# A change to a kernel

A Trainium2 kernel in raw Bass. Each change is traced through the code before it is run; then its result is given, and at the end why.

## The inputs

From the reference program:

~~~python
D_MODEL = 1024
BATCH = 1
SEQ = 512
DEPTH = 1
HEAD_DIM = 64
NSA_HEADS = 8
NSA_KV_GROUPS = 2
NSA_GROUP_SIZE = NSA_HEADS // NSA_KV_GROUPS
CMP_BLOCK = 32
CMP_STRIDE = 16
CMP_HIDDEN = 128
SEL_BLOCK = 64
SEL_TOP_N = 16
WINDOW = 512
Q_BLOCK = 128
FORCE_BONUS = 1.0e4
ROPE_THETA = 500000.0
ROPE_DIM = HEAD_DIM // 4
SGU_GROUPS = 4
SGU_CHUNK = 128
SGU_WIDTH = 512
SGU_GROUP_DIM = SGU_WIDTH // SGU_GROUPS
FFN_HIDDEN = -(-(8 * D_MODEL) // (3 * 256)) * 256
Q_WIDTH = NSA_HEADS * HEAD_DIM
KV_WIDTH = NSA_KV_GROUPS * HEAD_DIM
NSA_GATE_WIDTH = 3 * NSA_HEADS
MERGE_GATE_WIDTH = 2 * D_MODEL
IN_PROJ_WIDTH = Q_WIDTH + 6 * KV_WIDTH + NSA_GATE_WIDTH + 2 * SGU_WIDTH + MERGE_GATE_WIDTH
DEEPNORM_ALPHA = (2.0 * DEPTH) ** 0.25
DEEPNORM_BETA = (8.0 * DEPTH) ** -0.25
LN_EPS = 1e-5
NEG_INF = -1e30
kernel_name = "nsa_gmlp_hybrid_deepnorm"
~~~

The reference program's inputs, by name, type and shape:

~~~text
x: float32 [1, 512, 1024]
positions: int32 [1, 512]
w_in: float32 [1, 1024, 4376]
pe_ck: float32 [1, 32, 64]
w_ck1: float32 [1, 2048, 128]
w_ck2: float32 [1, 128, 64]
pe_cv: float32 [1, 32, 64]
w_cv1: float32 [1, 2048, 128]
w_cv2: float32 [1, 128, 64]
ln_sgu_g: float32 [1, 512]
ln_sgu_b: float32 [1, 512]
w_spatial: float32 [1, 4, 128, 128]
b_spatial: float32 [1, 4, 128]
w_branch_nsa: float32 [1, 512, 1024]
w_branch_sgu: float32 [1, 512, 1024]
w_out: float32 [1, 1024, 1024]
ln1_g: float32 [1, 1024]
ln1_b: float32 [1, 1024]
w_ffn_gate: float32 [1, 1024, 2816]
w_ffn_up: float32 [1, 1024, 2816]
w_ffn_down: float32 [1, 2816, 1024]
ln2_g: float32 [1, 1024]
ln2_b: float32 [1, 1024]
~~~

## The kernel

This version passes the check below. Parts that the changes do not touch are left out, as marked.

~~~python
def build_layer(nc, T):
    import math
    from contextlib import ExitStack
    import numpy as np
    import concourse.bass as bass
    from concourse import mybir
    fp32 = mybir.dt.float32
    f32r = mybir.dt.float32r
    i32 = mybir.dt.int32
    ALU = mybir.AluOpType
    ACT = mybir.ActivationFunctionType
    AX = mybir.AxisListType
    ds = bass.ds
    P = 128
    SEQ, D = T["x"].shape[1:]
    MT = SEQ // P
    KD = D // P
    DH = 64
    G, R = 2, 4
    PAIRS = R
    NCB = 31
    NB = 32
# ... lines 23 to 40 left out
    N_MERGE = 2 * D // 256
    U_BRANCH = U_FILL0 + N_MERGE - 2
    U_OUT = U_BRANCH + 4
    U_FFN = U_OUT + 4
    U_DOWN = U_FFN + FT
    U_SEVEN = U_FFN + 4
    N_SEVEN = FT - 4
    N_DOWN = FT // 2
    TILE_ORDER = (0, 1, 3, 2)
# ... lines 50 to 71 left out
    with ExitStack() as ctx:
        def sb(name, shape, dt, scope=ctx):
            return scope.enter_context(nc.sbuf_tensor(name, shape, dt))
        def sem(name):
            return ctx.enter_context(nc.semaphore(name))
# ... lines 77 to 81 left out
        stage = (stage0, stage1)
# ... lines 83 to 132 left out
        rinv = sb("rinv", [P, 2, G], fp32, first)
        vstat = sb("vstat", [P, MT, 6], fp32, first)
        vmv = sb("vmv", [P, MT, 2], fp32, first)
        vrs = sb("vrs", [P, 4, MT], fp32, first)
        first.close()
        second = ExitStack()
        hid_sg = sb("hid_sg", [P, 2, SEQ], fp32, second)
        y = sb("y", [P, MT, D], fp32, second)
        lng = sb("lng", [P, 2, D], fp32, second)
        lnb = sb("lnb", [P, 2, D], fp32, second)
        stat = sb("stat", [P, MT, 2, 6], fp32, second)
# ... lines 144 to 149 stand in the diff
        second_h = sb("second_h", [P, 2048], f32r, early)
        second_l = sb("second_l", [P, 2048], f32r, early)
        first_h = sb("first_h", [P, 2048], f32r, early)
        first_l = sb("first_l", [P, 2048], f32r, early)
        early.close()
        fact = sb("fact", [P, FT, SEQ], fp32, second)
        second.close()
        raw = arena[:, :].rearrange("p (c m n) -> p c m n", c=5, m=MT)
        q_raw, kva, v_raw, u_raw = raw[:, 0], raw[:, 1], raw[:, 2], raw[:, 4]
        kvb = arena[:, 6144:6144 + MT * N_KVB].rearrange("p (m n) -> p m n", m=MT)
        kvb_end = 6144 + MT * N_KVB
# ... lines 161 to 177 left out
        pch, pcl = [vz_pc[:, 512 + 2 * P * i:512 + 2 * P * (i + 1)] for i in range(2)]
        def pair_parts(t, bank):
            return [(t[DH * a:DH * a + DH, P * a:P * a + P], bank[DH * a:DH * a + DH, 0:P]) for a in range(2)]
# ... lines 181 to 189 left out
        def each_head(src):
            return src.rearrange("p (g k n) -> p g k n", g=G, k=1).broadcast_to([P, G, PAIRS, NB])
# ... lines 192 to 198 left out
        hth = ath[:, :].rearrange("p (k s) -> p k s", k=KD)
        htl = atl[:, :].rearrange("p (k s) -> p k s", k=KD)
        late_h, late_l = ath[:, 0:2048], atl[:, 0:2048]
        def raw_quads(b, ks, f):
            return stage[b][:, :].rearrange("p (k n) -> p k n", k=8)[:, ks, P * f:P * f + P]
# ... lines 204 to 217 left out
        ps = ctx.enter_context(nc.psum_tensor("ps", [P, 8, 512], fp32))
        PT0, O0, M0 = 2, 4, 6
        def ring(t, slot):
            return t[slot][:, :] if t is stage else t[:, slot, :]
# ... lines 222 to 230 left out
        def arrived(u):
            if u < U_FILL0:
                return u % 2, 32 * (u // 2)
            if u <= U_BRANCH:
                return 0, 32 * (U_FILL0 // 2 - 1) + 32 * (u - U_FILL0 + 1)
            return u % 2, 32 * (u // 2) + LATE[u % 2]
        def late_count(u, slot):
            return 16 * (u - slot) + LATE[slot]
        w_arrived = [sem("w_arrived0"), sem("w_arrived1")]
        w_hi, w_lo, w_used = sem("w_hi"), sem("w_lo"), sem("w_used")
# ... lines 241 to 269 left out
        s_done, s_max, s_exp, rinv_ok = sem("s_done"), sem("s_max"), sem("s_exp"), sem("rinv_ok")
        p_ok = [sem("p_ok0"), sem("p_ok1")]
        pt_done, pt_hi, pt_lo = sem("pt_done"), sem("pt_hi"), sem("pt_lo")
        ct_done, ct_hi, ct_lo = sem("ct_done"), sem("ct_hi"), sem("ct_lo")
        pv_done, o_hi, o_lo = sem("pv_done"), sem("o_hi"), sem("o_lo")
        o_top, o_end, vz_zero, vs_ok = sem("o_top"), sem("o_end"), sem("vz_zero"), sem("vs_ok")
        st_done, st_hi, st_lo = sem("st_done"), sem("st_hi"), sem("st_lo")
        sig_ok = sem("sig_ok")
        br_done, br_prod = sem("br_done"), sem("br_prod")
        mg_ok, mg_hi, mg_lo = sem("mg_ok"), sem("mg_hi"), sem("mg_lo")
        x2_arrived, ln_arrived = sem("x2_arrived"), sem("ln_arrived")
        var_ok, sq_ok = sem("var_ok"), sem("sq_ok")
        h_ok = [sem("h_ok0"), sem("h_ok1")]
        ht_done, ht_hi, ht_lo = sem("ht_done"), sem("ht_hi"), sem("ht_lo")
        ffn_half, silu_ok, fact_ok = sem("ffn_half"), sem("silu_ok"), sem("fact_ok")
        t_raw, t_hi, t_lo = sem("t_raw"), sem("t_hi"), sem("t_lo")
        mix_s1, mix_s2, mix_s3, mix_s4 = [sem(f"mix_s{k}") for k in range(1, 5)]
        quad_hi, quad_lo = sem("quad_hi"), sem("quad_lo")
# ... lines 288 to 293 stand in the diff
        STEPS = [(qt, g, pr, br) for qt in TILE_ORDER for g in range(G) for pr in range(2) for br in range(3)]
        N_STEPS = len(STEPS)
        SOFT_STEPS = [a for a in range(N_STEPS) if STEPS[a][3] < 2]
# ... lines 297 to 302 stand in the diff
        share = [FILL_SHARE[STEPS[i][0] if i < N_STEPS else -1] * FILL_BRANCH[i % 3] for i in range(N_STEPS + 3)]
        FILL_AT = [FILL_FIRST + round((PIECES - FILL_FIRST) * sum(share[:i]) / sum(share)) for i in range(N_STEPS + 4)]
        def fills_done(i):
            return FILL_AT[i] // KD
        QUARTERS = [[] for _ in range(N_STEPS + 3)]
        for v in range(N_FILL - 1):
            end = next(i for i in range(N_STEPS + 3) if fills_done(i + 1) >= 2 * v + 2)
            for quarter in range(4):
                at = end - end % 3 + 2 + 3 * (quarter // 2)
                QUARTERS[min(at, N_STEPS + 2)].append((U_FILL0 + v + 2, quarter))
        class Steps:
            def __init__(self, eng, s):
# ... lines 315 to 322 left out
        def _(sp):
            def load(u, slot, parts, lo=None):
                sp.wait_ge(w_lo, u - 1 if lo is None else lo)
                for dst, src in parts:
                    sp.dma_start(dst, src).then_inc(w_arrived[slot], 16)
            def rows4(d, slot, kh, col, n):
                s = w4(stage, slot, n)
                return [(s[:, 2 * i:2 * i + 2, :], d[:, 4 * kh + 2 * i:4 * kh + 2 * i + 2, ds(col, n)])
                        for i in range(2)]
            def rows8(d, slot, col):
                s = w8(stage, slot)
                return [(s[:, 4 * i:4 * i + 4, :], d[:, 4 * i:4 * i + 4, ds(col, 256)]) for i in range(2)]
            for k in range(KD):
                sp.dma_start(x_sb[:, :, P * k:P * k + P], x_d[:, :, P * k:P * k + P]).then_inc(x_arrived[k], 16)
                sp.dma_start(w4(stage, k // 4)[:, k % 4, :], w_in_d[:, k, C_Q:C_Q + 512]).then_inc(q_arrived[k], 16)
# ... lines 338 to 344 left out
            for dst, src in smalls:
                sp.dma_start(dst, src, allow_slow_non_contiguous=True).then_inc(small_arrived, 16)
# ... lines 347 to 353 left out
            def rows16(d, slot):
                s = w16(stage, slot)
# ... lines 356 to 363 left out
            def nsa_rows(col):
                s = w4(stage, 0)
                return [(s[DH * g:DH * g + DH, :, :], nsa_d[g][:, :, ds(col, 512)]) for g in range(G)]
            load(U_BRANCH, 0, nsa_rows(0), U_BRANCH)
            sp.wait_ge(pv_done, N_STEPS)
            load(U_BRANCH + 1, 1, rows4(sgu_d, 1, 0, 0, 512))
            load(U_BRANCH + 2, 0, nsa_rows(512))
            load(U_BRANCH + 3, 1, rows4(sgu_d, 1, 0, 512, 512))
# ... lines 372 to 380 left out
            with sp.Fori(0, FT // 2) as i:
                load(2 * i + U_FFN, 0, rows8(gate_d, 0, 256 * i))
                load(2 * i + U_FFN + 1, 1, rows8(up_d, 1, 256 * i))
            def down(j, slot):
                s = w2d(stage, slot)
# ... lines 386 to 402 left out
        def _(pool):
# ... lines 404 to 420 left out
            for i in range(2):
                for m in range(MT):
                    step(pool.tensor_scalar(ang[:, i, m, :], freq[:, :], pos_f[:, m:m + 1], None, ALU.mult))
                step(pool.tensor_scalar(turns[:, i], ang[:, i], 1.0 / (2 * math.pi), 0.25 * i, ALU.mult, ALU.add))
            step(pool.tensor_scalar(turns[:, :], turns[:, :], MAGIC, None, ALU.add))
            step(pool.tensor_scalar(turns[:, :], turns[:, :], -MAGIC, None, ALU.add))
            for part in (PI_1, PI_2, PI_3):
                step(pool.tensor_scalar(tmp_b[:, :], turns[:, :], -part, None, ALU.mult))
                step(pool.tensor_tensor(ang[:, :], ang[:, :], tmp_b[:, :], ALU.add))
            step(pool.tensor_scalar(ang[:, 1], ang[:, 1], math.pi / 2, None, ALU.add))
# ... lines 431 to 438 left out
            def rotate(src, dst, heads):
                t = [rope_t[:, i, :, 0:heads, :] for i in range(4)]
                x1, x2 = src[..., 0:HALF], src[..., HALF:2 * HALF]
# ... lines 442 to 452 left out
            for col in (0, 2 * P):
# ... lines 454 to 456 left out
                step(pool.tensor_tensor(k[..., HALF:2 * HALF], t[2], t[3], ALU.add))
# ... lines 458 to 460 left out
            step(pool.tensor_tensor(q_heads[..., HALF:2 * HALF], t[2], t[3], ALU.add))
# ... lines 462 to 466 left out
            pool.tensor_tensor(k[..., HALF:2 * HALF], t[2], t[3], ALU.add).then_inc(roped, 1)
            pool.wait_ge(pe_ok, 1)
            for c, tok in ((0, tok_k), (1, tok_v)):
                step(pool.memset(flat[:, c, :, :, NCB:NB], 0.0))
                pool.wait_ge(tok, 4)
                for g in range(G):
                    src = tok2[:, c, g, :].rearrange("p (n j) -> p j n", j=8)
                    for jh in range(2):
                        step(pool.tensor_tensor(
                            flat[:, c, 8 * jh:8 * jh + 8, g, 0:NCB], src[:, :, jh:jh + NCB],
                            pe_t[:, c, 8 * jh:8 * jh + 8].rearrange("p (j n) -> p j n", n=1).broadcast_to([P, 8, NCB]),
                            ALU.add))
                src = flat[:, c].rearrange("p j g n -> p (j g n)")
                step(pool.tensor_copy(flath[:, c, :], src))
                pool.tensor_tensor(flatl[:, c, :], src, flath[:, c, :].bitcast(fp32),
# ... lines 482 to 484 left out
            pool.wait_ge(w_lo, U_MERGE1 + 1)
            for br, v in ((0, kva[:, :, 3 * P:4 * P]), (1, kvb[:, :, P:2 * P])):
                for g in range(G):
                    src = v[:, :, DH * g:DH * g + DH]
                    hi = v_t[:, br, :, g, g, :]
                    step(pool.tensor_copy(hi, src))
                    pool.tensor_tensor(v_t[:, br, :, g, 1 - g, :], src, hi.bitcast(fp32),
                                       ALU.subtract).then_inc(vs_ok, 1)
            for i in range(N_STEPS + 3):
                if i - 1 in SOFT:
                    a = SOFT[i - 1]
                    n = P * (STEPS[i - 1][0] + 1)
# ... lines 497 to 499 left out
                if i % 12 == 2 and 14 <= i < N_STEPS:
                    n = i // 12
                    qt = TILE_ORDER[n - 1]
                    pool.wait_ge(o_top, PAIRS * n)
                    pool.tensor_tensor(otl[:, :, P * qt:P * qt + P], otop[:, :, :], obot[:, :, :],
                                       ALU.add).then_inc(o_lo, 1)
            def mix_first(n, b, again=True):
                pool.wait_ge(w_arrived[b], late_count(n + U_SEVEN, b))
                if again:
                    pool.wait_ge(quad_lo, 3 * n - 1)
                pool.tensor_tensor(quads(mix, 0), raw_quads(b, K0, 1), raw_quads(b, K1, 1),
                                   ALU.add).then_inc(mix_s1, 1)
            def mix_third(n, b):
# ... lines 513 to 518 stand in the diff
            mix_first(1, 1)
            mix_third(1, 1)
            with pool.Fori(1, N_SEVEN // 2) as j:
                for b in range(2):
                    mix_first(2 * j + b, b)
                    mix_third(2 * j + b, b)
        @block.scalar
        def _(act):
            def split(u, slot, n=2048):
                came, count = arrived(u)
                act.wait_ge(w_arrived[came], count)
                act.wait_ge(w_used, u - 1)
                act.copy(wh[:, slot, 0:n], stage[came][:, 0:n]).then_inc(w_hi, 1)
            def late_split(u, slot):
                act.wait_ge(w_arrived[slot], 16 * (u - slot) + LATE[slot])
                act.wait_ge(w_used, u - 1)
                act.copy(wh[:, slot, :], stage[slot][:, :]).then_inc(w_hi, 1)
            def hi(dst, src):
                return act.copy(dst, src)
            for k in range(KD):
                act.wait_ge(xt_done, k + 1)
                hi(xh[:, k, :], ps[:, 4 + k % 4, :]).then_inc(xt_hi, 1)
                act.wait_ge(q_arrived[k], 16)
                hi(w4(wh, k // 4)[:, k % 4, :], w4(stage, k // 4)[:, k % 4, :]).then_inc(
                    quarter_hi if k % 4 < 3 else w_hi, 1)
            def take_rows(c, dst, n, m):
                act.wait_ge(rows_done, 3 * c + m + 1)
                act.copy(dst[:, m, :], ps[:, m, 0:n]).then_inc(raw_act, 1)
            def chunk(u, c, dst, n, n_next=2048, both=True):
                split(u + 2, 0, n_next)
                for m in (0, 2):
                    take_rows(c, dst, n, m)
# ... lines 551 to 572 left out
            def operand_hi(t):
                act.wait_ge(tr_done, t + 1)
                bank = ps[:, 4 + t % 4, :]
                if t < 4:
                    for shifted in range(2):
                        for g in range(G):
                            of, to = rows_of(g), rows_of(g ^ shifted)
                            hi(k_t(ath, t - 2, g)[to, :], bank[of, :]).then_inc(op_hi, 1)
                else:
                    for h in range(2):
                        r = rows_of(h)
                        act.mul(q_t((t - 4) // 2)[r, 2 * (t % 2) + h, :], bank[r, :], -SCALE).then_inc(op_hi, 1)
# ... lines 585 to 591 left out
            hi(w2h[:, :, :], w2[:, :, :]).then_inc(w2_hi, 1)
# ... lines 593 to 599 left out
            def take_merge(f, u, second):
                if second:
# ... lines 602 to 612 left out
            def hidden_hi(c):
                act.wait_ge(hid_tr, c + 1)
                src = ps[:, 2 + c, 256:256 + G * NB]
                if c == 0:
                    hi(hidh[:, :], src).then_inc(hid_hi, 1)
                else:
                    hi(hvh[:, :, :, :], each_head(src)).then_inc(hid_hi, 1)
# ... lines 620 to 624 left out
            hi(wth[:, :, :].rearrange("p g t -> p (g t)"), ps[:, 5, :]).then_inc(wt_hi, 1)
# ... lines 626 to 628 left out
            for g in range(G):
                act.mul(kz_diag[0][g], ps[:, 2, NB * g:NB * g + NB].rearrange("p (k n) -> p k n", k=1).broadcast_to(
# ... lines 631 to 636 left out
            hi(oth[:, :, :], v_raw).then_inc(vh_ok, 1)
# ... lines 638 to 643 left out
            for j in range(PAIRS):
                for g in range(G):
                    r = slice(NB * j, NB * j + NB)
                    hi(vz[r, g, j % 2, g, :], ps[r, 3, DH * g:DH * g + DH]).then_inc(cmp_hi, 1)
# ... lines 648 to 652 left out
            def take_o(w):
                qt, g, pr, _ = STEPS[3 * w]
# ... lines 655 to 658 left out
                act.copy(obot[r, 2 * pr:2 * pr + 2, :],
                         ps[other, O0 + w % 2, 0:2 * P].rearrange("p (k t) -> p k t", k=2)).then_inc(o_hi, 1)
                hi(oth[r, 2 * pr:2 * pr + 2, P * qt:P * qt + P],
                   ps[r, O0 + w % 2, 0:2 * P].rearrange("p (k t) -> p k t", k=2)).then_inc(o_hi, 1)
            f_out = 0
            act.wait_ge(mix_done, 4)
            for i in range(N_STEPS + 3):
                if 2 <= i < N_STEPS + 2:
                    a = i - 2
                    n = 2 * P * (STEPS[a][0] + 1)
                    if a >= 1 and PT_BANKS[a]:
                        act.wait_ge(pv_done, a)
                    for b in range(PT_BANKS[a]):
                        act.wait_ge(pt_done, PT_BEFORE[a] + b + 1)
                        w = min(512, n - 512 * b)
                        hi(pth[:, 512 * b:512 * b + w], ps[:, PT0 + b, 0:w]).then_inc(pt_hi, 1)
                if i in CMP_AT:
                    w = CMP_AT[i] // 6
# ... lines 677 to 683 stand in the diff
                if i in SOFT:
                    a = SOFT[i]
                    n = P * (STEPS[i][0] + 1)
                    for hh in range(2):
                        p = prob[:, a % 2, hh, 0:n]
                        act.wait_ge(s_max, 2 * a + hh + 1)
                        act.activation(p, p, ACT.Exp, bias=nmax[:, a % 2, hh:hh + 1], scale=-1.0,
                                       accum_out=rsum[:, a % 2, hh:hh + 1]).then_inc(s_exp, 1)
                while f_out < fills_done(i + 1):
                    u = U_FILL0 + f_out // 2
                    take_merge(4 + f_out, u, f_out % 2 == 1)
                    f_out += 1
                for u, quarter in QUARTERS[i]:
                    if quarter == 0:
                        act.wait_ge(w_arrived[0], arrived(u)[1])
                        act.wait_ge(w_used, u - 1)
                    part = slice(512 * quarter, 512 * quarter + 512)
                    last = act.copy(wh[:, u % 2, part], stage[0][:, part])
                    last.then_inc(quarter_hi if quarter < 3 else w_hi, 1)
            for k in range(4):
                act.wait_ge(st_done, k + 1)
                hi(sgh[:, k, :], ps[:, 4 + k, :]).then_inc(st_hi, 1)
            act.wait_ge(merge_out, 16)
            for f in (0, 8, 4, 12):
                if f == 8:
                    late_split(U_BRANCH + 1, 1)
                act.activation(merge[:, f:f + 4, :], merge[:, f:f + 4, :], ACT.Sigmoid).then_inc(sig_ok, 1)
            with act.Fori(0, 2) as c:
                late_split(2 * c + U_BRANCH + 2, 0)
# ... lines 713 to 715 left out
                late_split(2 * c + U_BRANCH + 3, 1)
            def split_to(dst, u, slot, used):
                act.wait_ge(w_arrived[slot], arrived(u)[1])
                act.wait_ge(w_used, used)
                act.copy(dst, stage[slot][:, :]).then_inc(w_hi, 1)
            late_split(U_OUT + 2, 0)
            late_split(U_OUT + 3, 1)
            split_to(first_h[:, :], U_FFN, 0, U_BRANCH)
            def root(k):
                m = k % MT
                act.wait_ge(var_ok, k + 1)
                act.activation(nrm[:, m, 1:2], nrm[:, m, 0:1], ACT.Sqrt).then_inc(sq_ok, 1)
            def ht_hi_of(m):
                act.wait_ge(ht_done, m + 1)
# ... lines 730 to 736 stand in the diff
            root(2)
            split_to(wh[:, 0, :], U_FFN + 2, 0, U_OUT + 3)
            ht_hi_of(2)
            root(3)
            ht_hi_of(3)
            split_to(wh[:, 1, :], U_FFN + 3, 1, U_FFN)
            def t_hi_of(k, q):
                act.wait_ge(t_raw, k + 1)
                hi(t_quad(xh, q), t_raw_quad(q)).then_inc(t_hi, 1)
            def silu_rows(i):
                u = 2 * i + U_FFN
                for f in range(2):
                    if f == 0:
                        act.wait_ge(ffn_half, 2 * i + 1)
                    else:
# ... lines 752 to 759 stand in the diff
            silu_rows(1)
            def mix_hi(n, pair):
                act.wait_ge((mix_s2, mix_s4)[pair], n + 1)
                if pair:
                    act.wait_ge(mix_s3, n + 1)
                hi(quads(wh, 2 + 2 * pair, 2), quads(mix, 2 * pair, 2)).then_inc(quad_hi, 1)
            def raw_hi(n, b):
                act.wait_ge(w_arrived[b], late_count(n + U_SEVEN, b))
                hi(quads(wh, 0, 2), raw_quads(b, K01, 0)).then_inc(quad_hi, 1)
            def last_hi(n, b):
                act.wait_ge(w_used, n + U_SEVEN)
                hi(quads(wh, 6), raw_quads(b, K1, 1)).then_inc(w_hi, 1)
# ... lines 772 to 801 left out
            hi(spare_quad(wh), fact[:, 0, :]).then_inc(tile0_hi, 1)
# ... lines 803 to 811 left out
            act.wait_ge(w_arrived[0], late_count(U_DOWN, 0))
# ... lines 813 to 815 left out
            hi(wh[:, 0, 0:1024], stage[0][:, 0:1024]).then_inc(quad_hi, 1)
            act.wait_ge(prod_done, 5 * n + 3)
            hi(wh[:, 0, 1024:2048], stage[0][:, 1024:2048]).then_inc(w_hi, 1)
            hi(ah[:, 0, 1, :], fact[:, 1, :]).then_inc(a_hi, 1)
# ... lines 820 to 829 left out
            split_to(late_h, U_DOWN + N_DOWN - 2, 1, U_DOWN)
            tiles_hi(N_DOWN - 2, 2)
            tiles_hi(N_DOWN - 1, 3)
            split_to(wh[:, 1, :], U_DOWN + N_DOWN - 1, 0, U_DOWN + N_DOWN - 3)
# ... lines 834 to 836 left out
        def _(dve):
            step = Steps(dve, dve_step)
            def split(u, slot, n=2048):
                dve.wait_ge(w_hi, u + 1)
                dve.tensor_tensor(wl[:, slot, 0:n], stage[slot][:, 0:n], wh[:, slot, 0:n].bitcast(fp32),
                                  ALU.subtract).then_inc(w_lo, 1)
            def fill_split(u):
                dve.wait_ge(w_hi, u + 1)
                dve.tensor_tensor(wl[:, u % 2, :], stage[0][:, :], wh[:, u % 2, :].bitcast(fp32),
                                  ALU.subtract).then_inc(w_lo, 1)
            def lo(dst, src, h):
                return dve.tensor_tensor(dst, src, h.bitcast(fp32), ALU.subtract)
            for k in range(KD):
                dve.wait_ge(xt_hi, k + 1)
                lo(xl[:, k, :], ps[:, 4 + k % 4, :], xh[:, k, :]).then_inc(xt_lo, 1)
                if k % 4 < 3:
                    dve.wait_ge(quarter_hi, 3 * (k // 4) + k % 4 + 1)
                else:
                    dve.wait_ge(w_hi, k // 4 + 1)
                lo(w4(wl, k // 4)[:, k % 4, :], w4(stage, k // 4)[:, k % 4, :], w4(wh, k // 4)[:, k % 4, :]).then_inc(
                    quarter_lo if k % 4 < 3 else w_lo, 1)
            def chunk(u, c, dst, n, n_next=2048, both=True):
                split(u + 2, 0, n_next)
                dve.wait_ge(rows_done, 3 * c + 2)
                dve.tensor_copy(dst[:, 1, :], ps[:, 1, 0:n]).then_inc(raw_dve, 1)
                dve.wait_ge(w_used, u + 2)
                dve.tensor_copy(dst[:, 3, :], ps[:, 3, 0:n]).then_inc(raw_dve, 1)
# ... lines 864 to 874 left out
            def operand_lo(t):
                bank = ps[:, 4 + t % 4, :]
                if t < 4:
                    dve.wait_ge(op_hi, 4 * (t - 1))
                    for shifted in range(2):
                        for g in range(G):
                            of, to = rows_of(g), rows_of(g ^ shifted)
                            lo(k_t(atl, t - 2, g)[to, :], bank[of, :], k_t(ath, t - 2, g)[of, :]).then_inc(op_lo, 1)
# ... lines 883 to 897 left out
            lo(w2l[:, :, :], w2[:, :, :], w2h[:, :, :]).then_inc(w2_lo, 1)
# ... lines 899 to 908 left out
            dve.tensor_scalar(vrs[:, 0, :], vmv[:, :, 1], EPS, None, ALU.add).then_inc(vsq_in, 1)
            def normalise_v():
# ... lines 911 to 914 left out
                step(dve.tensor_scalar(vrs[:, 3, :], vrs[:, 3, :], -0.5, 1.5, ALU.mult, ALU.add))
                step(dve.tensor_tensor(vrs[:, 3, :], vrs[:, 3, :], vrs[:, 2, :], ALU.mult))
                for m in range(MT):
                    step(dve.scalar_tensor_tensor(out=v_raw[:, m, :], in0=v_raw[:, m, :], scalar=vmv[:, m, 0:1],
                                                  in1=ln_g[:, :], op0=ALU.subtract, op1=ALU.mult))
                    dve.scalar_tensor_tensor(out=v_raw[:, m, :], in0=v_raw[:, m, :], scalar=vrs[:, 3, m:m + 1],
                                             in1=ln_b[:, :], op0=ALU.mult, op1=ALU.add).then_inc(vln_ok, 1)
            def hidden_lo(c):
                dve.wait_ge(hid_hi, c + 1)
                src = ps[:, 2 + c, 256:256 + G * NB]
                if c == 0:
                    lo(hidl[:, :], src, hidh[:, :]).then_inc(hid_lo, 1)
                else:
                    lo(hvl[:, :, :, :], each_head(src), hvh[:, :, :, :]).then_inc(hid_lo, 1)
            split(U_CV, 0)
            dve.wait_ge(wt_hi, 1)
            lo(wtl[:, :, :].rearrange("p g t -> p (g t)"), ps[:, 5, :],
# ... lines 932 to 942 left out
            lo(otl[:, :, :], v_raw, oth[:, :, :]).then_inc(vl_ok, 1)
# ... lines 944 to 947 left out
            for j in range(PAIRS):
                for g in range(G):
                    r = slice(NB * j, NB * j + NB)
                    dve.wait_ge(cmp_hi, G + G * (j + 1))
                    lo(vz[r, g, j % 2, 1 - g, :], ps[r, 3, DH * g:DH * g + DH], vz[r, g, j % 2, g, :]).then_inc(cmp_lo, 1)
            dve.wait_ge(masks_ready, 4)
            for g in range(G):
                dve.wait_ge(sc_done, g + 1)
                step(dve.tensor_tensor(pcmp[:, g], ps[:, g, :].rearrange("p (m k n) -> p m k n", m=MT, k=PAIRS),
                                       cbias[:, :, :].rearrange("p m (k n) -> p m k n", k=1).broadcast_to(
                                           [P, MT, PAIRS, NB]), ALU.add))
# ... lines 959 to 964 left out
            for gs in range(4):
                dve.wait_ge(mix_done, gs + 1)
                uv = u_raw[:, :, P * gs:P * gs + P]
                dve.scalar_tensor_tensor(out=uv, in0=ps[:, 2 + gs, :].rearrange("p (n c) -> p n c", n=MT),
                                         scalar=bsp[:, gs:gs + 1], in1=uv, op0=ALU.add,
                                         op1=ALU.mult).then_inc(sgu_ok, 1)
            def weigh_cmp(part):
                if part == 0:
                    dve.wait_ge(sc_exp, 1)
                    step(dve.tensor_reduce(csum_f, rows, AX.X, ALU.add))
# ... lines 975 to 985 left out
            def norm_prob(i):
                a = SOFT[i]
                qt, g, pr, br = STEPS[i]
# ... lines 989 to 991 left out
                dve.tensor_tensor(rinv[:, a % 2, :], rinv[:, a % 2, :], gates[:, qt, g, 2 * pr:2 * pr + 2, 1 + br],
                                  ALU.mult).then_inc(rinv_ok, 1)
                dve.wait_ge(rinv_ok, a + 1)
                dve.tensor_scalar(prob[:, a % 2, 0, 0:n], prob[:, a % 2, 0, 0:n], rinv[:, a % 2, 0:1],
                                  None, ALU.mult).then_inc(p_ok[0], 1)
            def lo_prob(a):
                n = 2 * P * (STEPS[a][0] + 1)
                for b in range(PT_BANKS[a]):
                    dve.wait_ge(pt_hi, PT_BEFORE[a] + b + 1)
                    part = slice(512 * b, min(512 * b + 512, n))
# ... lines 1002 to 1008 stand in the diff
                u, cols = U_FILL0 + 1, slice(*((0, 512), (512, 1024), (1024, 2048))[part])
                dve.wait_ge(w_hi, u + 1)
                last = lo(wl[:, u % 2, cols], stage[0][:, cols], wh[:, u % 2, cols])
                if part == 2:
                    last.then_inc(w_lo, 1)
            def lo_quarter(u, quarter):
                if quarter < 3:
                    dve.wait_ge(quarter_hi, 6 + 3 * (u - U_FILL0 - 2) + quarter + 1)
                else:
                    dve.wait_ge(w_hi, u + 1)
                part = slice(512 * quarter, 512 * quarter + 512)
                last = lo(wl[:, u % 2, part], stage[0][:, part], wh[:, u % 2, part])
                if quarter == 3:
                    last.then_inc(w_lo, 1)
            for i in range(N_STEPS + 3):
                if i - 1 in SOFT:
                    norm_prob(i - 1)
                if i in SOFT:
                    a = SOFT[i]
                    n = P * (STEPS[i][0] + 1)
                    if a >= 2:
                        dve.wait_ge(pt_done, PT_BEFORE[SOFT_STEPS[a - 2] + 1])
                    for hh in range(2):
                        dve.wait_ge(s_done, 2 * a + hh + 1)
                        dve.tensor_tensor_reduce(out=prob[:, a % 2, hh, 0:n], in0=ps[:, hh, 0:n], in1=mask[:, SEQ - n:SEQ],
                                                 scale=1.0, scalar=-NEG, op0=ALU.add, op1=ALU.min,
                                                 accum_out=nmax[:, a % 2, hh:hh + 1]).then_inc(s_max, 1)
# ... lines 1036 to 1040 left out
                if 2 <= i < N_STEPS + 2:
                    lo_prob(i - 2)
                if i in CMP_AT:
                    lo_cmp(CMP_AT[i] // 6)
                if i >= 5 and i % 3 == 2:
                    w = (i - 5) // 3
                    qt, g, pr, _ = STEPS[3 * w]
                    r = slice(DH * g, DH * g + DH)
                    dve.wait_ge(o_hi, 2 * w + 2)
                    lo(otop[r, 2 * pr:2 * pr + 2, :], ps[r, O0 + w % 2, 0:2 * P].rearrange("p (k t) -> p k t", k=2),
                       oth[r, 2 * pr:2 * pr + 2, P * qt:P * qt + P]).then_inc(o_top, 1)
                    if qt == TILE_ORDER[-1]:
                        dve.wait_ge(o_top, w + 1)
                        dve.tensor_tensor(otl[r, 2 * pr:2 * pr + 2, P * qt:P * qt + P], otop[r, 2 * pr:2 * pr + 2, :],
                                          obot[r, 2 * pr:2 * pr + 2, :], ALU.add).then_inc(o_end, 1)
                if i < 3:
                    weigh_cmp(i)
            for u, quarter in QUARTERS[N_STEPS + 2]:
                lo_quarter(u, quarter)
            for k in range(4):
                dve.wait_ge(st_hi, k + 1)
                lo(sgl[:, k, :], ps[:, 4 + k, :], sgh[:, k, :]).then_inc(st_lo, 1)
            split(U_BRANCH + 1, 1)
            with dve.Fori(0, 2) as c:
                dve.wait_ge(sig_ok, 2 * c + 2)
                for f in range(4):
                    if f < 3:
                        dve.wait_ge(br_done, 6 * c + f + 1)
                    else:
                        dve.wait_ge(w_used, 2 * c + U_BRANCH + 1)
                    gt = merge[:, ds(4 * c + f, 1), :]
                    dve.tensor_tensor(gt, gt, ps[:, f:f + 1, :], ALU.mult).then_inc(br_prod, 1)
                split(2 * c + U_BRANCH + 2, 0)
                for f in range(4):
                    if f < 3:
                        dve.wait_ge(br_done, 6 * c + 3 + f + 1)
                    else:
                        dve.wait_ge(w_used, 2 * c + U_BRANCH + 2)
# ... lines 1079 to 1081 left out
                    dve.tensor_tensor(gn, gn, gt, ALU.add).then_inc(mg_ok, 1)
# ... lines 1083 to 1085 left out
                split(2 * c + U_BRANCH + 3, 1)
            def split_to(dst, src_h, u, slot):
                dve.wait_ge(w_hi, u + 1)
                lo(dst, stage[slot][:, :], src_h).then_inc(w_lo, 1)
            def moments(m, half):
                return dve.bn_stats(stat[:, m, half, :], y[:, m, 512 * half:512 * half + 512])
            def add_rows(m, half, bank):
                ym = y[:, m, 512 * half:512 * half + 512]
                return dve.scalar_tensor_tensor(out=ym, in0=ym, scalar=ALPHA, in1=ps[:, bank, :], op0=ALU.mult,
                                                op1=ALU.add)
            def variance(m, groups=None):
# ... lines 1097 to 1102 stand in the diff
                def centre(quarter):
                    c = slice(256 * quarter, 256 * quarter + 256)
# ... lines 1105 to 1110 stand in the diff
                centre(1)
                dve.wait_ge(dve_step, at)
                step.later(dve.scalar_tensor_tensor(out=t, in0=r, scalar=v, in1=r, op0=ALU.mult, op1=ALU.mult))
                at = step.n
                centre(2)
                dve.wait_ge(dve_step, at)
                step.later(dve.tensor_scalar(t, t, -0.5, 1.5, ALU.mult, ALU.add))
                at = step.n
                centre(3)
                dve.wait_ge(dve_step, at)
                step(dve.tensor_tensor(t, t, r, ALU.mult))
                for half in range(2):
# ... lines 1123 to 1133 stand in the diff
                if m < 3:
                    dve.wait_ge(rows_done, 15 + m + 1)
                else:
                    dve.wait_ge(w_used, U_OUT + 2)
                add_rows(m, 0, m).then_inc(mg_lo, 1)
                dve.wait_ge(mg_lo, KD + m + 1)
                moments(m, 0)
            split(U_OUT + 3, 1)
            split_to(first_l[:, :], first_h[:, :], U_FFN, 0)
            dve.wait_ge(ln_arrived, 64)
            for m in range(MT):
                if m < 3:
                    dve.wait_ge(rows_done, 18 + m + 1)
                else:
                    dve.wait_ge(w_used, U_FFN)
                add_rows(m, 1, m).then_inc(mg_lo, 1)
# ... lines 1150 to 1163 stand in the diff
                                       h_quad(htl, ks, half).bitcast(fp32), ALU.add))
            def differ(out, x, z):
                dve.tensor_tensor(t_raw_quad(out), t_raw_quad(x), t_raw_quad(z), ALU.subtract).then_inc(t_raw, 1)
            dve.wait_ge(ht_lo, MT)
            whole(2, K0, 1)
            whole(0, K0, 0)
            differ(0, 2, 0)
            whole(1, K1, 1)
            differ(2, 1, 2)
            dve.wait_ge(t_raw, 2)
            differ(1, 1, 0)
# ... lines 1175 to 1177 left out
            def rows_of_fact(i):
                for f in range(2):
# ... lines 1180 to 1182 left out
                    else:
                        dve.wait_ge(w_used, 2 * i + U_FFN + 2)
# ... lines 1185 to 1187 left out
            split(U_FFN + 3, 1)
            for k, q in enumerate((0, 2, 1, 3)):
                dve.wait_ge(t_hi, k + 1)
                lo(t_quad(xl, q), t_raw_quad(q), t_quad(xh, q)).then_inc(t_lo, 1)
# ... lines 1192 to 1197 left out
            def raw_lo(n, b):
                dve.wait_ge(quad_hi, 3 * n + 1)
                lo(quads(wl, 0, 2), raw_quads(b, K01, 0), quads(wh, 0, 2)).then_inc(quad_lo, 1)
            def mix_lo(n, pair):
                dve.wait_ge(quad_hi, 3 * n + 2 + pair)
                lo(quads(wl, 2 + 2 * pair, 2), quads(mix, 2 * pair, 2), quads(wh, 2 + 2 * pair, 2)).then_inc(quad_lo, 1)
            def last_lo(n, b):
                dve.wait_ge(w_hi, n + U_SEVEN + 1)
                lo(quads(wl, 6), raw_quads(b, K1, 1), quads(wh, 6)).then_inc(w_lo, 1)
# ... lines 1207 to 1212 left out
            def sum_11(n, b):
# ... lines 1214 to 1217 left out
                dve.tensor_tensor(tile_half(n, b, 0, 0), first, prod(1), ALU.add).then_inc(prod_read, 1)
            def sums_shared(n, b, begin=False):
# ... lines 1220 to 1222 left out
                dve.tensor_tensor(shared, first, prod(5), ALU.add).then_inc(prod_read, 1)
                dve.wait_ge(prod_read, 4 * n + 2)
                dve.tensor_tensor(tile_half(n, b, 1, 1), shared, prod(4), ALU.add).then_inc(prod_read, 1)
            def sum_12(n, b):
                dve.wait_ge(prod_done, 5 * n + 4)
                dve.wait_ge(prod_read, 4 * n + 3)
                dve.tensor_tensor(tile_half(n, b, 0, 1), tile_half(n, b, 1, 1), prod(6), ALU.add).then_inc(sum_ok, 1)
            def sum_22(n, b):
# ... lines 1231 to 1233 left out
                dve.tensor_tensor(half, half, prod(7), ALU.add)
                dve.tensor_tensor(tile_half(n, b, 1, 0), shared, prod(7), ALU.add).then_inc(prod_read, 1)
            def sum_21(n, b):
# ... lines 1237 to 1239 left out
                dve.tensor_tensor(half, half, prod(2), ALU.add).then_inc(sum_ok, 1)
# ... lines 1241 to 1269 left out
            lo(spare_quad(wl), fact[:, 0, :], spare_quad(wh)).then_inc(tile0_lo, 1)
# ... lines 1271 to 1280 left out
            def first_down(part):
                if part:
                    dve.wait_ge(w_hi, U_DOWN + 1)
# ... lines 1284 to 1286 left out
                return lo(wl[:, 0, cols], stage[0][:, cols], wh[:, 0, cols])
# ... lines 1288 to 1294 left out
            first_down(1).then_inc(w_lo, 1)
            dve.wait_ge(a_hi, 1)
            lo(al[:, 0, 1, :], fact[:, 1, :], ah[:, 0, 1, :]).then_inc(a_lo, 1)
# ... lines 1298 to 1307 left out
            split_to(late_l, late_h, U_DOWN + N_DOWN - 2, 1)
            tiles_lo(N_DOWN - 2, 2)
            tiles_lo(N_DOWN - 1, 3)
            split_to(wl[:, 1, :], wh[:, 1, :], U_DOWN + N_DOWN - 1, 0)
# ... lines 1312 to 1319 left out
        def _(pe):
# ... lines 1321 to 1327 left out
            def transpose(out, in_, k=P):
                return pe.transpose(out, in_, ident[0:k, 0:k])
# ... lines 1330 to 1336 left out
            def awake(n):
                for _ in range(n):
# ... lines 1339 to 1343 left out
            for k in range(KD):
# ... lines 1345 to 1349 left out
                else:
                    pe.wait_ge(w_lo, k // 4 + 1)
# ... lines 1352 to 1359 left out
            def tokens(u, lh, ll, n, before, after=None):
                for kh in range(2):
                    pe.wait_ge(w_lo, u + kh + 1)
# ... lines 1363 to 1389 left out
            def operand(t):
# ... lines 1391 to 1400 left out
                for m in range(MT):
                    src = (kva[:, m, P * t:P * t + P] if t < 3 else
                           kvb[:, m, 0:P] if t == 3 else q_raw[:, m, P * (t - 4):P * (t - 4) + P])
                    last = transpose(ps[:, 4 + t % 4, P * m:P * m + P], src)
# ... lines 1405 to 1409 left out
            def merge_piece(u, piece, f):
                half, k = piece // KD, piece % KD
                if piece == 0:
                    pe.wait_ge(w_lo, u + 1)
# ... lines 1414 to 1420 left out
            def compress(c, u):
                pe.wait_ge(w_lo, u + 1)
# ... lines 1423 to 1481 left out
                mm3(ps[:, 2 + gs, :], wth[:, gs, :], wtl[:, gs, :], oth[:, :, cols], otl[:, :, cols],
                    True, True).then_inc(mix_done, 1)
            piece = 0
            def fill(until):
                nonlocal piece
                while piece < until:
                    merge_piece(U_FILL0 + piece // (2 * KD), piece % (2 * KD), 4 + piece // KD)
                    piece += 1
            fill(FILL_AT[0])
            for i in range(N_STEPS + 3):
# ... lines 1492 to 1499 stand in the diff
                        else:
                            pe.wait_ge(s_max, 2 * SOFT[i] - 1 + hh)
                        mm2(ps[:, hh, 0:n], q_t(g)[:, 2 * pr + hh, P * qt:P * qt + P], k_t(ath, br, g)[:, 0:n],
                            k_t(atl, br, g)[:, 0:n], True, True).then_inc(s_done, 1)
                if i >= 3:
                    a = i - 3
                    qt, g, pr, br = STEPS[a]
                    w = a // 3
                    if br == 0 and w >= 2:
                        pe.wait_ge(o_top, w - 1)
                    out = ps[:, O0 + w % 2, 0:2 * P]
# ... lines 1511 to 1519 left out
                    else:
                        pe.wait_ge(ct_lo, a // 6 + 1)
                        last = mm2(out, vz[:, g, pr, :, :], pch, pcl, False, True)
                    last.then_inc(pv_done, 1)
                if 2 <= i < N_STEPS + 2:
                    a = i - 2
                    qt, g, pr, br = STEPS[a]
                    if a == 0:
                        pe.wait_ge(sgu_ok, 4)
                    if br < 2:
                        s = SOFT[a]
                        for b in range(PT_BANKS[a]):
                            for hh in range(2):
                                if b == 0:
                                    pe.wait_ge(p_ok[hh], s + 1)
                                for kt in range(2 * b, min(2 * b + 2, qt + 1)):
                                    at = 2 * P * (kt % 2) + P * hh
                                    last = transpose(ps[:, PT0 + b, at:at + P], prob[:, s % 2, hh, P * kt:P * kt + P])
                            last.then_inc(pt_done, 1)
                if i in CMP_AT:
                    a = CMP_AT[i]
# ... lines 1541 to 1548 stand in the diff
                if k == 0:
                    pe.wait_ge(o_lo, MT - 1)
                    pe.wait_ge(o_end, PAIRS)
                if k == 2:
                    pe.wait_ge(merge_out, 2 * N_MERGE)
                for m in range(MT):
                    last = transpose(ps[:, 4 + k, P * m:P * m + P], u_raw[:, m, P * k:P * k + P])
                last.then_inc(st_done, 1)
            with pe.Fori(0, 2) as c:
                for b, (oh, ol) in enumerate(((oth, otl), (sgh, sgl))):
                    pe.wait_ge(w_lo, 2 * c + U_BRANCH + b + 1)
# ... lines 1560 to 1575 left out
            def h_transposed(m):
                for h in h_ok:
                    pe.wait_ge(h, m + 1)
                if m >= 2:
                    pe.wait_ge(ht_lo, m - 1)
# ... lines 1581 to 1595 left out
            pe.wait_ge(w_lo, U_OUT + 3)
            last_rows(0, 0)
            last_rows(1, 0)
            pe.wait_ge(w_lo, U_OUT + 4)
# ... lines 1600 to 1607 left out
            def ffn_tile(b, f, gh, gl, tok=slice(0, SEQ)):
                for k in range(KD):
                    col = slice(P * f, P * f + P)
                    last = mm3(ps[:, 2 * b + f, tok], gh[:, k, col], gl[:, k, col], hth[:, k, tok], htl[:, k, tok],
                               k == 0, k == KD - 1)
                return last
            views = [tuple(t[:, :].rearrange("p (k n) -> p k n", k=8) for t in pair)
                     for pair in ((first_h, first_l), (second_h, second_l))]
            h_transposed_at = {(0, 1): 2, (1, 1): 3}
            pe.wait_ge(ht_lo, 2)
            for half in range(2):
                tok = slice(SEQ // 2 * half, SEQ // 2 * half + SEQ // 2)
                for b, (gh, gl) in enumerate(views):
                    if half == 0:
                        pe.wait_ge(w_lo, U_FFN + b + 1)
                        pe.wait_ge(mg_lo, KD + MT + 2 * b + 2)
                    elif b == 0:
                        pe.wait_ge(ht_lo, MT)
# ... lines 1626 to 1632 left out
            for b in range(2):
                pe.wait_ge(w_lo, U_FFN + 2 + b + 1)
# ... lines 1635 to 1641 left out
            def seven(n, begin=False):
# ... lines 1643 to 1645 left out
                product(0, 0, h_quad(hth, K0, 0), h_quad(htl, K0, 0)).then_inc(prod_done, 1)
                if not begin:
                    pe.wait_ge(prod_read, 4 * n - 3)
                product(1, 1, h_quad(hth, K1, 0), h_quad(htl, K1, 0)).then_inc(prod_done, 1)
# ... lines 1650 to 1657 left out
                product(4, 6, h_quad(hth, K1, 1), h_quad(htl, K1, 1)).then_inc(prod_done, 1)
                product(5, 7, t_quad(xh, 2), t_quad(xl, 2)).then_inc(prod_done, 1)
                pe.wait_ge(w_lo, n + U_SEVEN + 1)
# ... lines 1661 to 1675 left out
            def down_unit(j, slot):
                pe.wait_ge(w_lo, U_DOWN + 1 + j)
# ... lines 1678 to 1698 left out
            pe.wait_ge(w_lo, U_DOWN + 1)
# ... lines 1700 to 1711 left out
            for m in range(MT):
                order = ([(half, j) for half in range(2) for j in range(3)] if m else
                         [(half, j) for j in range(3) for half in range(2)])
                for half, j in order:
                    ring, dh, dl = late[j]
                    if m == 0 and half == 0:
                        pe.wait_ge(w_lo, U_DOWN + N_DOWN - 2 + j)
# ... lines 1719 to 1741 left out
~~~

## The check

Each version is built for the chip and then run in the instruction-level simulator with its race detector on. The run must end, and the outputs must be finite and agree with the reference within bounds. A version can fail by a data race, a semaphore race, a deadlock, NaN or inf, wrong values, a read of memory that it has not written, or a refusal by the build. The simulator fills memory that was never written with NaN and refuses most reads of bytes that still belong to an earlier tile. The race detector takes semaphore waits and drains, with what follows from them, as order. Queue order serves between TensorE's matmuls and transposes, except in the row-tile case below; on another engine it does not order a compute instruction's write after an earlier compute instruction's read, whatever the distance. It also counts as data races, when nothing orders them, two engines on one PSUM bank and 32-partition quadrant, reads included; two matmuls from different row tiles of one tiling mode into one bank and quadrant; and two Pool instructions in which different Q7 cores both read or both write the same 16 partitions, the cores being counted from each operand's start partition. A wait on an engine's compute instruction covers its earlier compute instructions. Most reads of SBUF or PSUM bytes last written under another tensor's name are refused, padding included.

## Change 1, to the kernel above

~~~diff
--- before.py
+++ after.py
@@ -144,6 +144,7 @@
         mv = sb("mv", [P, MT, 2], fp32, second)
         nrm = sb("nrm", [P, MT, 5], fp32, second)
         mix = sb("mix", [P, 4, 512], fp32, second)
+        scrap = sb("scrap", [P, 1], fp32, second)
         part_sum = sb("part_sum", [P, 2, 256], fp32, second)
         early = ExitStack()
         sb("fact_before", [P, FT - 16, SEQ], fp32, early)
@@ -288,6 +289,7 @@
         prod_done, prod_copy, prod_read, sum_ok = sem("prod_done"), sem("prod_copy"), sem("prod_read"), sem("sum_ok")
         tile0_hi, tile0_lo, tile0_used = sem("tile0_hi"), sem("tile0_lo"), sem("tile0_used")
         a_hi, a_lo = sem("a_hi"), sem("a_lo")
+        second_neg, second_in = sem("second_neg"), sem("second_in")
         rows_out = sem("rows_out")
         stored = sem("stored")
         block = ctx.enter_context(nc.Block())
@@ -297,6 +299,8 @@
         SOFT = {a: s for s, a in enumerate(SOFT_STEPS)}
         PT_BANKS = [0 if br == 2 else (qt + 2) // 2 for qt, g, pr, br in STEPS]
         PT_BEFORE = [sum(PT_BANKS[:a]) for a in range(N_STEPS + 1)]
+        def cmp_bank(w):
+            return ps[:, O0 + (w + 1) % 2, 2 * P:3 * P]
         CMP_AT = {(4 if a == 2 else a): a for a in range(N_STEPS) if STEPS[a][2:] == (0, 2)}
         N_FILL = N_MERGE - 2
         PIECES = N_FILL * 2 * KD
@@ -513,6 +517,12 @@
                 pool.wait_ge(mix_s4, n + 1)
                 pool.tensor_tensor(quads(mix, 3), raw_quads(b, K0, 0), raw_quads(b, K0, 1),
                                    ALU.subtract).then_inc(mix_s3, 1)
+            pool.wait_ge(second_neg, 1)
+            pool.dma_start(second_l[:, :], stage[1][:, :], accum_op=ALU.add).then_inc(second_in, 16)
+            pool.wait_ge(second_in, 16)
+            pool.wait_ge(w_hi, U_FFN + 2)
+            pool.wait_ge(w_lo, U_FFN + 1)
+            pool.memset(scrap[:, :], 0.0).then_inc(w_lo, 1)
             pool.wait_ge(t_lo, 2)
             mix_first(0, 0, False)
             mix_third(0, 0)
@@ -677,7 +687,7 @@
                     if w:
                         act.wait_ge(pv_done, 6 * w)
                     act.wait_ge(ct_done, w + 1)
-                    last = [hi(dst, src) for dst, src in pair_parts(pch, ps[:, 0, :])][-1]
+                    last = [hi(dst, src) for dst, src in pair_parts(pch, cmp_bank(w))][-1]
                     last.then_inc(ct_hi, 1)
                 if i >= 5 and i % 3 == 2:
                     take_o((i - 5) // 3)
@@ -730,7 +740,9 @@
                 hi(hth[:, :, P * m:P * m + P],
                    ps[:, 4 + 2 * (m % 2):6 + 2 * (m % 2), :].rearrange("p b (k t) -> p (b k) t", k=4)).then_inc(ht_hi, 1)
             root(0)
-            split_to(second_h[:, :], U_FFN + 1, 1, U_BRANCH)
+            act.wait_ge(w_arrived[1], arrived(U_FFN + 1)[1])
+            act.mul(second_l[:, :], stage[1][:, :], -1.0).then_inc(second_neg, 1)
+            hi(second_h[:, :], stage[1][:, :]).then_inc(w_hi, 1)
             root(1)
             ht_hi_of(0)
             ht_hi_of(1)
@@ -752,8 +764,8 @@
                         act.wait_ge(w_used, u + 1)
                     act.activation(hid_sg[:, f, :], ps[:, f, :], ACT.Silu).then_inc(silu_ok, 1)
             t_hi_of(0, 0)
+            silu_rows(0)
             t_hi_of(1, 2)
-            silu_rows(0)
             t_hi_of(2, 1)
             t_hi_of(3, 3)
             act.wait_ge(fact_ok, 2)
@@ -1002,7 +1014,7 @@
                     lo(ptl[:, part], ps[:, PT0 + b, 0:part.stop - part.start], pth[:, part]).then_inc(pt_lo, 1)
             def lo_cmp(w):
                 dve.wait_ge(ct_hi, w + 1)
-                for (dst, src), (h, _) in zip(pair_parts(pcl, ps[:, 0, :]), pair_parts(pch, ps[:, 0, :])):
+                for (dst, src), (h, _) in zip(pair_parts(pcl, cmp_bank(w)), pair_parts(pch, cmp_bank(w))):
                     last = lo(dst, src, h)
                 last.then_inc(ct_lo, 1)
             def first_fill(part):
@@ -1097,6 +1109,11 @@
                 groups = stat[:, m, :, :] if groups is None else groups
                 step(dve.bn_aggr(mv[:, m, :], groups.rearrange("p a b -> p (a b)")))
                 dve.tensor_scalar(nrm[:, m, 0:1], mv[:, m, 1:2], EPS, None, ALU.add).then_inc(var_ok, 1)
+            def ht_lo_of(m):
+                dve.wait_ge(ht_hi, m + 1)
+                lo(htl[:, :, P * m:P * m + P],
+                   ps[:, 4 + 2 * (m % 2):6 + 2 * (m % 2), :].rearrange("p b (k t) -> p (b k) t", k=4),
+                   hth[:, :, P * m:P * m + P]).then_inc(ht_lo, 1)
             def norm(k):
                 ln, m = divmod(k, MT)
                 v, root, r, t = [nrm[:, m, c:c + 1] for c in range(4)]
@@ -1105,6 +1122,8 @@
                     step.later(dve.scalar_tensor_tensor(out=y[:, m, c], in0=y[:, m, c], scalar=mv[:, m, 0:1],
                                                         in1=lng[:, ln, c], op0=ALU.subtract, op1=ALU.mult))
                 centre(0)
+                if k == 2:
+                    ht_lo_of(1)
                 dve.wait_ge(sq_ok, k + 1)
                 step.later(dve.reciprocal(r, root))
                 at = step.n
@@ -1123,11 +1142,6 @@
                     c = slice(512 * half, 512 * half + 512)
                     dve.scalar_tensor_tensor(out=y[:, m, c], in0=y[:, m, c], scalar=t, in1=lnb[:, ln, c],
                                              op0=ALU.mult, op1=ALU.add).then_inc(h_ok[half], 1)
-            def ht_lo_of(m):
-                dve.wait_ge(ht_hi, m + 1)
-                lo(htl[:, :, P * m:P * m + P],
-                   ps[:, 4 + 2 * (m % 2):6 + 2 * (m % 2), :].rearrange("p b (k t) -> p (b k) t", k=4),
-                   hth[:, :, P * m:P * m + P]).then_inc(ht_lo, 1)
             dve.wait_ge(x2_arrived, 16)
             split(U_OUT + 2, 0)
             for m in range(MT):
@@ -1150,14 +1164,12 @@
                 dve.wait_ge(mg_lo, KD + MT + m + 1)
                 step(moments(m, 1))
                 variance(m)
-                if m == 2:
-                    split_to(second_l[:, :], second_h[:, :], U_FFN + 1, 1)
-                    ht_lo_of(1)
                 norm(m)
                 if m == 1:
                     ht_lo_of(0)
             ht_lo_of(2)
             ht_lo_of(3)
+            dve.wait_ge(w_lo, U_FFN + 2)
             split(U_FFN + 2, 0)
             def whole(q, ks, half):
                 step(dve.tensor_tensor(t_raw_quad(q), h_quad(hth, ks, half).bitcast(fp32),
@@ -1492,8 +1504,6 @@
                 if i in SOFT:
                     qt, g, pr, br = STEPS[i]
                     n = P * (qt + 1)
-                    if i - 1 in CMP_AT:
-                        pe.wait_ge(ct_lo, CMP_AT[i - 1] // 6 + 1)
                     for hh in range(2):
                         if i == 0:
                             pe.wait_ge(sc_max, 1)
@@ -1541,8 +1551,7 @@
                     qt, g, pr, br = STEPS[a]
                     if a == 2:
                         pe.wait_ge(pcmp_ok, 1)
-                    pe.wait_ge(s_max, 2 * SOFT[max(b for b in SOFT_STEPS if b <= i)] + 1)
-                    transpose(ps[:, 0, 0:P],
+                    transpose(cmp_bank(a // 6),
                               pcmp[:, g, qt, :, :].rearrange("p k n -> p (k n)")).then_inc(ct_done, 1)
                 fill(FILL_AT[i + 1])
             for k in range(4):
~~~

### Trace

1. Hunks in order.
- `scrap` [P,1] fp32 is added to the second scope after `mix`.
- Semaphores `second_neg` and `second_in` are added.
- `cmp_bank(w)` is `ps[:, O0 + (w + 1) % 2, 256:384]`, so bank 4 or 5 (`O0` is 4).
- Pool gains an accumulating DMA into `second_l`, waits, and a memset of `scrap` that increments `w_lo`.
- ACT's `pch` copy reads `cmp_bank(w)` instead of bank 0.
- ACT's split of U_FFN+1 becomes a negated write of `second_l`, then the copy to `second_h`.
- `silu_rows(0)` moves ahead of `t_hi_of(1, 2)`.
- DVE's `lo_cmp` reads `cmp_bank(w)`.
- `ht_lo_of` is defined earlier, and `ht_lo_of(1)` is called inside `norm` at k == 2.
- DVE loses its split of U_FFN+1 and gains `dve.wait_ge(w_lo, U_FFN + 2)`.
- PE loses the `ct_lo` wait ahead of the score matmuls and the `s_max` wait ahead of the compressed transpose, which now writes `cmp_bank(a // 6)`.

2. `scrap`: 4 bytes, padded at most slightly; `part_sum` and the early tensors shift equally. The total cannot be formed from the printed lines. Only the memset writes it and nothing reads it.

3. Is the `second_l` value right? ACT writes -round(stage) in f32r, and the DMA adds stage, giving stage minus its rounded part, as `lo` did. FT is 22, so `fact_before` is 12288 bytes and four 8192-byte tensors fill the rest of `fact`'s 45056. The bytes are first written under `second_l` by ACT, then read and written by the DMA under that name. The Trainium skill (DMA: Bandwidth & Descriptors) ties accumulate and cast to DMAs from GpSimd, which is the issuer here. It does not say whether one DMA may do both; no printed line refuses it.

4. Is that DMA ordered? `pool.wait_ge(second_neg, 1)` covers ACT's write, and ACT had waited for `w_arrived[1]`. The same page warns that an accumulate reads its destination and writes it later; nobody else touches `second_l` until `w_lo` reaches U_FFN+2. Pool waits for `second_in` at the full 16, which is the landed count. The dropped `w_used` wait at U_BRANCH was already met by ACT at `split_to(first_h[:, :], U_FFN, 0, U_BRANCH)`. Earlier users of the bytes under `second_l` on DVE precede `var_ok` 1, which `root(0)` waits on.

5. Does `w_lo` stay single-valued? DVE's split of U_FFN takes it to U_FFN+1. Pool waits for that and for `w_hi` at U_FFN+2, then increments to U_FFN+2. DVE waits for U_FFN+2 before `split(U_FFN + 2, 0)`. SP's load of U_FFN+3 into slot 1 waits for `w_lo` at U_FFN+2, so both readers of `stage[1]` are finished. PE's wait at U_FFN+2 (b = 1) gets both operands through Pool's waits. Those increments are totally ordered.

6. Can these waits lock? ACT needs `var_ok` 1 and `w_arrived[1]`; Pool needs ACT and the U_FFN split, which DVE makes ahead of all row work of the second half. DVE's new wait follows `ht_lo_of(3)`. No cycle is visible.

7. `ht_lo_of(1)` in `norm(2)`: it waits for `ht_hi` 2. ACT issues `ht_hi_of(1)` before `root(2)`, and it rests on PE's transposes of `norm(1)` rows. The wait for `sq_ok` comes after it on DVE, so nothing waits backwards. The second normalisation uses k from 4 up, so the call is made once.

8. `silu_rows(0)` earlier: it waits for `ffn_half` 1 and a `w_used` count. PE's first tiles need `w_lo`, `mg_lo` and `ht_lo`, all made before DVE's `t_raw` work. PE's printed waits for them do not name `t_hi`. No lock shows.

9. Now the compressed transpose. STEPS has 12 steps per tile, and CMP entries are a = 2, 8, 14, ..., with w = a // 6 = 0, 1, 2, .... The first runs at i = 4, the others at i = a. PV at trip i serves a = i-3 in bank `O0 + (a // 3) % 2`.

10. Trip i = 4, w = 0: bank 5. Its earlier user was the mixing output (`ps[:, 2 + gs, :]`, gs = 3), read by DVE before `sgu_ok` 4, and PE waited for that at a == 0. PV's first use of bank 5 is window 1 at i = 6. At i = 5 PE waits for `ct_lo` 1 for a = 2 (br 2), so both readers are finished. This trip holds.

11. Trip i = 8, w = 1: `(1 + 1) % 2` is 0, so bank 4. Are earlier reads of bank 4 over? Window 0 was taken at i = 5 by ACT, then by DVE behind `o_hi` 2. PE at i = 8 first transposes for a = 6 and waits for `p_ok[0]` 5. DVE increments that in `norm_prob(6)` at i = 7, after its read at i = 5. The write itself is safe.

12. What follows on bank 4? At i = 9 PV has a = 6, br 0, window 2, `out = ps[:, O0 + w % 2, 0:2 * P]`: bank 4 over all partitions. ACT's copy to `pch` and DVE's `lo` read columns 256:384 of the same bank and quadrants. Does PE wait for them? Its waits, one by one:
- `pe.wait_ge(o_top, w - 1)` is `o_top` 1, from window 0 at DVE's i = 5, before `lo_cmp(1)`.
- The score matmuls at i = 9 wait for `s_max` 11 and 12, from a = 7, which DVE made at its i = 7.
- The P operands for a = 6 come from `lo_prob(6)`. On DVE at i = 8 that stands before `lo_cmp`, and on ACT the `pth` copies stand before the `pch` copy.
- `ct_lo` 2 is asked for only at br 2, a = 8, which is i = 11.
- The removed `if i - 1 in CMP_AT: pe.wait_ge(ct_lo, ...)` stood exactly at i = 9.

Lines 1511 to 1519 are left out, and fill waits are partly unseen; the printed waits leave the PV write and the two reads unordered.

13. Does disjoint column use excuse it? No. The Trainium skill (PSUM) says any TensorE write with a ScalarE or VectorE access to one bank and quadrant collides, disjoint columns included, and the check counts it as a race. Values in columns 256:384 would survive in a plain ordering, so the result would be a race and not wrong numbers.

14. Even w for contrast: w = 2 at i = 14 uses bank 5, where window 3 has just ended. ACT reads `cmp_bank` before `take_o(3)`, and window 5 waits for `o_top` 4, which follows `lo_cmp(2)` on DVE. So even indices from 2 up are covered; odd ones (1, 3, 5, 7) target the bank PV opens on the very next trip, since that window is always 2w, even.

15. Weighing: the `second_l` path, the moved `ht_lo_of(1)` and the `silu_rows(0)` order close. A build refusal of the accumulating f32r DMA remains a small possibility. The likely first failure is a PSUM bank race at i = 9, PE's window 2 in bank 4 against ACT's and DVE's reads of the compressed transpose. The forecast is a data race.

Verdict before the run: it fails with a data race (chance of passing: 6 in 100).

### Result

The version failed with a data race.

~~~text
PsumBankConflict: PSUM bank conflict (core 0): PE WRITE(ps) and the earlier Activation READ(ps) both use PSUM bank 4, partitions 0-31, and nothing orders them: the earlier instruction is Activation instruction #113 and engine PE is only synchronized with Activation instructions through #112.
Prior Instruction I-797 : ACT TensorCopy wait:S[ct_done]>=2 out=[dt.float32r@vz_pc_set+512:[[1024, 64], [1, 128]]] in=[dt.float32@ps_set+2304:[[4096, 64], [1, 128]]] 
Current Instruction I-4179 :  PE Matmult wait:S[pt_lo]>=5 out=[dt.float32@ps_set+2048:[[4096, 128], [1, 256]]] in=[dt.float32r@pth_set:[[1152, 128], [1, 256]], dt.float32r@vs_set+128:[[2048, 128], [1, 128]]] start_tensor_calc=True stop_tensor_calc=False tile_size=(128, 128) tile_position=(0, 0) 
~~~

## Trying a fix

Step 12: ACT's `ct_done` 2 copy reads offset 2304, bank 4 column 256; PE's `pt_lo` 5 matmul opens window 2 there. Even w hides another race: DVE's `lo_cmp` against ACT's `take_o` in bank 5. Bank 5 throughout plus a `ct_lo` wait before `take_o` cures both.

~~~diff
--- before.py
+++ after.py
@@ -301,5 +301,5 @@
         PT_BEFORE = [sum(PT_BANKS[:a]) for a in range(N_STEPS + 1)]
         def cmp_bank(w):
-            return ps[:, O0 + (w + 1) % 2, 2 * P:3 * P]
+            return ps[:, O0 + 1, 2 * P:3 * P]
         CMP_AT = {(4 if a == 2 else a): a for a in range(N_STEPS) if STEPS[a][2:] == (0, 2)}
         N_FILL = N_MERGE - 2
@@ -691,4 +691,6 @@
                     last.then_inc(ct_hi, 1)
                 if i >= 5 and i % 3 == 2:
+                    if i in CMP_AT:
+                        act.wait_ge(ct_lo, CMP_AT[i] // 6 + 1)
                     take_o((i - 5) // 3)
                 if i in SOFT:
~~~

Window 2w then opens in bank 4, away from the compressed reads. Window 2w+1 returns to bank 5 behind `o_top` 2w, which follows `lo_cmp(w)`; for w = 0, `ct_lo` 1 at trip 5 covers it. ACT's new wait needs only its own `ct_hi` and earlier work, so no cycle shows. The main risk is a later fault around `second_l`, whose byte sharing and DMA ordering rest partly on left-out lines. Chance of passing: 72 in 100.

The patched version passed the check.

The pass confirms that bank 5 throughout, together with the `ct_lo` wait, leaves no fault for the check to find; it was not run on a chip. The patch cures the fault and orders `take_o` behind `lo_cmp` in the `CMP_AT` trips from 8 on; at odd w the two had used different banks and could overlap. "Even w hides another race" is too wide: w = 0 runs at trip 4, where `i >= 5` bars `take_o`. For w = 2, 4 and 6 it guesses at the left-out lines of `take_o`. A `ct_lo` wait ahead of PE's br 0 matmul would order its write after both compressed reads, but would leave `take_o` and `lo_cmp` unordered in bank 5 at w = 2, 4 and 6.

## Why change 1 failed

The rule that decides is in the check's text and the PSUM page of the Trainium skill: two engines on one bank and quadrant collide, whatever the columns. Before the change the compressed transpose used bank 0, which is no PV bank, and the deleted `ct_lo` wait kept the next trip's score matmuls off it.

The same rule counts two reads. ACT's `take_o` and DVE's `lo_cmp` may therefore not read the same bank and quadrant unless a wait orders them.

On a chip. That page reports wrong reads and an error status, so a chip could give wrong values if the two accesses overlap in time; not run there.

The trace in hindsight. The forecast was right, and step 12 decided it: its window, trip and missing `ct_lo` wait hold. Step 14 is unsupported in "even indices from 2 up are covered". At i = 14, w = 2, ACT's `take_o(3)` reads bank 5 while DVE's `lo_cmp(2)` reads `cmp_bank(2)`, also bank 5, and no printed wait orders those two reads; left-out lines in `take_o` could. It is a likely second fault that no run showed, and the patched version orders the pair with its `ct_lo` wait. The pass settles, for build and simulator, step 3's doubt about the f32r accumulating DMA and the orders in steps 4 to 8.

To carry over. When a scratch result moves into the unused columns of a PSUM accumulator bank, list every TensorE write and every ScalarE or VectorE read or write of that bank, at any column, in the quadrants the scratch result touches, and find the waits that order each pair from different engines, two reads included, above all where an old wait is deleted.
